# Reordering of ScalarE and VectorE work inside the blocked FFN gate/up turns

A Trainium2 kernel in raw Bass, reviewed for correctness before it was run.

## The reference

~~~python
import jax, jax.numpy as jnp
from jax import lax
import numpy as np
D_MODEL = 1024
BATCH = 1
SEQ = 512
DEPTH = 2
N_A_LAYERS = DEPTH // 2
N_B_LAYERS = DEPTH - N_A_LAYERS
EPS = 1e-5
N_MOD = 9
D_FF = 2816
FFN_HALF = 0.5
SSM_EXPAND = 2
D_INNER = SSM_EXPAND * D_MODEL
SSM_HEADDIM = 64
SSM_HEADS = D_INNER // SSM_HEADDIM
SSM_GROUPS = 8
SSM_STATE = 128
CONV_WIDTH = 4
CHUNK = 128
CONV_DIM = D_INNER + 2 * SSM_GROUPS * SSM_STATE
IN_PROJ_DIM = D_INNER + CONV_DIM + SSM_HEADS
ATT_HEADS = 16
KV_HEADS = 4
HEAD_DIM = 64
WINDOW = 128
kernel_name = "yoco_mamba2_swa_sink_macaron_adaln"
def rmsnorm(x, w):
    xf = x.astype(jnp.float32)
    y = xf * lax.rsqrt(jnp.mean(xf * xf, axis=-1, keepdims=True) + EPS)
    return (y * w.astype(jnp.float32)).astype(x.dtype)
def modulate(h, shift, scale):
    return h * (1 + scale[:, None, :]) + shift[:, None, :]
def swiglu(h, w_gu, w_down):
    g, u = jnp.split(h @ w_gu, 2, axis=-1)
    return (jax.nn.silu(g) * u) @ w_down
def causal_dwconv(u, w, b):
    y = lax.conv_general_dilated(u, w[:, None, :], window_strides=(1,),
                                 padding=[(CONV_WIDTH - 1, 0)],
                                 dimension_numbers=("NWC", "WIO", "NWC"),
                                 feature_group_count=u.shape[-1])
    return y + b
def ssd_scan(x, dt, A, Bm, Cm):
    b, l, h, p = x.shape
    g, n = Bm.shape[-2:]
    r = h // g
    nc = l // CHUNK
    X = (x * dt[..., None]).reshape(b, nc, CHUNK, g, r, p)
    a = jnp.moveaxis((dt * A).reshape(b, nc, CHUNK, g, r), 2, -1)
    a_cs = jnp.cumsum(a, axis=-1)
    Bc = Bm.reshape(b, nc, CHUNK, g, n)
    Cc = Cm.reshape(b, nc, CHUNK, g, n)
    idx = jnp.arange(CHUNK)
    causal = idx[:, None] >= idx[None, :]
    seg = a_cs[..., :, None] - a_cs[..., None, :]
    Lmat = jnp.exp(jnp.where(causal, seg, -jnp.inf))
    CB = jnp.einsum("bclgn,bcsgn->bcgls", Cc, Bc)
    y_diag = jnp.einsum("bcgrls,bcsgrp->bclgrp", CB[:, :, :, None] * Lmat, X)
    decay_to_end = jnp.exp(a_cs[..., -1:] - a_cs)
    chunk_states = jnp.einsum("bclgn,bcgrl,bclgrp->bcgrpn", Bc, decay_to_end, X)
    chunk_decay = jnp.exp(a_cs[..., -1])
    def step(state, inp):
        s_c, d_c = inp
        return state * d_c[..., None, None] + s_c, state
    init = jnp.zeros((b, g, r, p, n), jnp.float32)
    _, prev = lax.scan(step, init, (jnp.moveaxis(chunk_states, 1, 0),
                                    jnp.moveaxis(chunk_decay, 1, 0)))
    prev = jnp.moveaxis(prev, 0, 1)
    y_off = jnp.einsum("bclgn,bcgrpn,bcgrl->bclgrp", Cc, prev, jnp.exp(a_cs))
    return (y_diag + y_off).reshape(b, l, h, p)
def mamba2_mixer(h, w_in, conv_w, conv_b, dt_bias, a_log, d_skip, norm_w, w_out):
    b, l, _ = h.shape
    f32 = jnp.float32
    z, xbc, dt = jnp.split(h @ w_in, [D_INNER, D_INNER + CONV_DIM], axis=-1)
    xbc = jax.nn.silu(causal_dwconv(xbc, conv_w, conv_b))
    xs, Bm, Cm = jnp.split(xbc, [D_INNER, D_INNER + SSM_GROUPS * SSM_STATE], axis=-1)
    dt = jax.nn.softplus(dt.astype(f32) + dt_bias.astype(f32))
    A = -jnp.exp(a_log.astype(f32))
    xs_h = xs.astype(f32).reshape(b, l, SSM_HEADS, SSM_HEADDIM)
    y = ssd_scan(xs_h, dt, A,
                 Bm.astype(f32).reshape(b, l, SSM_GROUPS, SSM_STATE),
                 Cm.astype(f32).reshape(b, l, SSM_GROUPS, SSM_STATE))
    y = y + d_skip.astype(f32)[:, None] * xs_h
    y = y.reshape(b, l, D_INNER) * jax.nn.silu(z.astype(f32))
    yg = y.reshape(b, l, SSM_GROUPS, D_INNER // SSM_GROUPS)
    yg = yg * lax.rsqrt(jnp.mean(yg * yg, axis=-1, keepdims=True) + EPS)
    y = yg.reshape(b, l, D_INNER) * norm_w.astype(f32)
    return y.astype(h.dtype) @ w_out
def to_bands(t):
    b, l = t.shape[:2]
    nb = l // WINDOW
    blocks = t.reshape(b, nb, WINDOW, *t.shape[2:])
    prev = jnp.pad(blocks[:, :-1], ((0, 0), (1, 0)) + ((0, 0),) * (blocks.ndim - 2))
    return jnp.concatenate([prev, blocks], axis=2)
def shared_kv(x, norm_w, shift, scale, w_kv, b_kv):
    b, l, _ = x.shape
    h = modulate(rmsnorm(x, norm_w), shift, scale)
    k, v = jnp.split(h @ w_kv + b_kv, 2, axis=-1)
    k = k.reshape(b, l, KV_HEADS, HEAD_DIM)
    v = v.reshape(b, l, KV_HEADS, HEAD_DIM)
    return to_bands(k), to_bands(v)
def swa_sink_attention(h, k_band, v_band, w_q, b_q, sinks, w_o, b_o):
    b, l, _ = h.shape
    nb = l // WINDOW
    r = ATT_HEADS // KV_HEADS
    f32 = jnp.float32
    q = (h @ w_q + b_q).reshape(b, nb, WINDOW, KV_HEADS, r, HEAD_DIM)
    s = jnp.einsum("bnqkrd,bnskd->bkrnqs", q.astype(f32), k_band.astype(f32)) * HEAD_DIM ** -0.5
    qpos = jnp.arange(WINDOW)[:, None] + WINDOW
    kpos = jnp.arange(2 * WINDOW)[None, :]
    local = (kpos <= qpos) & (kpos > qpos - WINDOW)
    mask = local[None] & ((jnp.arange(nb)[:, None, None] > 0) | (kpos[None] >= WINDOW))
    logits = jnp.where(mask, s, -jnp.inf)
    sink = sinks.astype(f32).reshape(1, KV_HEADS, r, 1, 1)
    m = jnp.maximum(jnp.max(logits, axis=-1), sink)
    p = jnp.exp(logits - m[..., None])
    denom = jnp.sum(p, axis=-1) + jnp.exp(sink - m)
    probs = (p / denom[..., None]).astype(v_band.dtype)
    o = jnp.einsum("bkrnqs,bnskd->bnqkrd", probs, v_band)
    return o.reshape(b, l, ATT_HEADS * HEAD_DIM) @ w_o + b_o
def setup_inputs(seed: int = 0) -> dict:
    key = jax.random.key(seed)
    ks = jax.random.split(key, 32)
    f32 = jnp.float32
    nrm = lambda k, shape, s: jax.random.normal(k, shape, f32) * s
    D = D_MODEL
    dt0 = jnp.exp(jax.random.uniform(ks[10], (N_A_LAYERS, SSM_HEADS), f32,
                                     np.log(1e-3), np.log(1e-1)))
    dt_bias = dt0 + jnp.log(-jnp.expm1(-dt0))
    return {
        "x": nrm(ks[0], (BATCH, SEQ, D), 1.0),
        "c": nrm(ks[1], (BATCH, D), 1.0),
        "ffn_norm_w": 1.0 + nrm(ks[2], (DEPTH, 2, D), 0.02),
        "ffn_w_gu": nrm(ks[3], (DEPTH, 2, D, 2 * D_FF), D ** -0.5),
        "ffn_w_down": nrm(ks[4], (DEPTH, 2, D_FF, D), D_FF ** -0.5),
        "mod_w": nrm(ks[5], (DEPTH, D, N_MOD * D), 0.5 * D ** -0.5),
        "mod_b": nrm(ks[6], (DEPTH, N_MOD * D), 0.02),
        "mix_norm_w": 1.0 + nrm(ks[7], (DEPTH, D), 0.02),
        "ssm_w_in": nrm(ks[8], (N_A_LAYERS, D, IN_PROJ_DIM), D ** -0.5),
        "ssm_conv_w": nrm(ks[9], (N_A_LAYERS, CONV_WIDTH, CONV_DIM), CONV_WIDTH ** -0.5),
        "ssm_conv_b": nrm(ks[11], (N_A_LAYERS, CONV_DIM), 0.02),
        "ssm_dt_bias": dt_bias,
        "ssm_a_log": jnp.log(jax.random.uniform(ks[12], (N_A_LAYERS, SSM_HEADS), f32, 1.0, 16.0)),
        "ssm_d": 1.0 + nrm(ks[13], (N_A_LAYERS, SSM_HEADS), 0.1),
        "ssm_norm_w": 1.0 + nrm(ks[14], (N_A_LAYERS, D_INNER), 0.02),
        "ssm_w_out": nrm(ks[15], (N_A_LAYERS, D_INNER, D), D_INNER ** -0.5),
        "kv_norm_w": 1.0 + nrm(ks[16], (D,), 0.02),
        "kv_mod_w": nrm(ks[17], (D, 2 * D), 0.5 * D ** -0.5),
        "kv_mod_b": nrm(ks[18], (2 * D,), 0.02),
        "w_kv": nrm(ks[19], (D, 2 * KV_HEADS * HEAD_DIM), D ** -0.5),
        "b_kv": nrm(ks[20], (2 * KV_HEADS * HEAD_DIM,), 0.02),
        "attn_w_q": nrm(ks[21], (N_B_LAYERS, D, ATT_HEADS * HEAD_DIM), D ** -0.5),
        "attn_b_q": nrm(ks[22], (N_B_LAYERS, ATT_HEADS * HEAD_DIM), 0.02),
        "attn_sinks": nrm(ks[23], (N_B_LAYERS, ATT_HEADS), 0.5),
        "attn_w_o": nrm(ks[24], (N_B_LAYERS, ATT_HEADS * HEAD_DIM, D), (ATT_HEADS * HEAD_DIM) ** -0.5),
        "attn_b_o": nrm(ks[25], (N_B_LAYERS, D), 0.02),
        "final_norm_w": 1.0 + nrm(ks[26], (D,), 0.02),
    }
def reference(x, c, ffn_norm_w, ffn_w_gu, ffn_w_down, mod_w, mod_b, mix_norm_w,
              ssm_w_in, ssm_conv_w, ssm_conv_b, ssm_dt_bias, ssm_a_log, ssm_d,
              ssm_norm_w, ssm_w_out, kv_norm_w, kv_mod_w, kv_mod_b, w_kv, b_kv,
              attn_w_q, attn_b_q, attn_sinks, attn_w_o, attn_b_o, final_norm_w):
    c_act = jax.nn.silu(c)
    k_band = v_band = None
    for i in range(DEPTH):
        if i == N_A_LAYERS:
            kv_shift, kv_scale = jnp.split(c_act @ kv_mod_w + kv_mod_b, 2, axis=-1)
            k_band, v_band = shared_kv(x, kv_norm_w, kv_shift, kv_scale, w_kv, b_kv)
        mod = c_act @ mod_w[i] + mod_b[i]
        sh1, sc1, g1, shm, scm, gm, sh2, sc2, g2 = jnp.split(mod, N_MOD, axis=-1)
        h = modulate(rmsnorm(x, ffn_norm_w[i, 0]), sh1, sc1)
        x = x + FFN_HALF * g1[:, None, :] * swiglu(h, ffn_w_gu[i, 0], ffn_w_down[i, 0])
        h = modulate(rmsnorm(x, mix_norm_w[i]), shm, scm)
        if i < N_A_LAYERS:
            j = i
            y = mamba2_mixer(h, ssm_w_in[j], ssm_conv_w[j], ssm_conv_b[j], ssm_dt_bias[j],
                             ssm_a_log[j], ssm_d[j], ssm_norm_w[j], ssm_w_out[j])
        else:
            j = i - N_A_LAYERS
            y = swa_sink_attention(h, k_band, v_band, attn_w_q[j], attn_b_q[j],
                                   attn_sinks[j], attn_w_o[j], attn_b_o[j])
        x = x + gm[:, None, :] * y
        h = modulate(rmsnorm(x, ffn_norm_w[i, 1]), sh2, sc2)
        x = x + FFN_HALF * g2[:, None, :] * swiglu(h, ffn_w_gu[i, 1], ffn_w_down[i, 1])
    return rmsnorm(x, final_norm_w)
_drawn_inputs = setup_inputs
def setup_inputs(seed=0):
    import zlib
    import numpy as np
    out = dict(_drawn_inputs(seed))
    spreads = {}
    factors = {'ffn_norm_w': 8.0,
     'mix_norm_w': 6.58,
     'ssm_conv_b': 21.217,
     'ssm_d': 200.0,
     'ssm_norm_w': 26.613,
     'kv_norm_w': 21.356,
     'kv_mod_b': 8.0,
     'b_kv': 64.0,
     'attn_b_q': 8.0,
     'attn_sinks': 200.0,
     'attn_b_o': 64.0,
     'final_norm_w': 23.397}
    for name, (base, spread) in spreads.items():
        noise = np.random.default_rng([zlib.crc32(name.encode()), seed]).standard_normal(out[name].shape)
        drawn = base * np.exp(spread * noise) if base else spread * noise
        out[name] = __import__('jax').numpy.asarray(drawn.astype(out[name].dtype))
    for name, factor in factors.items():
        out[name] = (out[name] * factor).astype(out[name].dtype)
    return out
~~~

## The kernel before

This version passed the check below.

Parts that the change does not touch are left out, as marked.

~~~python
from contextlib import ExitStack
import concourse.bass as bass
from concourse import mybir
F32 = mybir.dt.float32
F32R = mybir.dt.float32r
ALU = mybir.AluOpType
ACT = mybir.ActivationFunctionType
AX = mybir.AxisListType
P = 128
D = 1024
T = 512
DT = D // P
FF = 2816
FT = FF // P
DIN = 2048
HEADS, GROUPS, HPG, HDIM = 32, 8, 4, 64
NCH = T // P
KV, QH = 4, 16
EPS = 1e-5
MASKED = -3.0e38
RING = 4
ONE = 1
SLAB = 8 * P
GU_SLABS = 2 * FT
DOWN_SPJ = 3
FFN_SLABS = GU_SLABS + DOWN_SPJ * DT
IN_SLABS = 6 * GROUPS
OUT_SLABS = 2 * DT
KV_SLABS = 4
Q_SLABS = DT
O_SLABS = DT
S_FFN0 = 0
S_IN = S_FFN0 + FFN_SLABS
S_OUT = S_IN + IN_SLABS
S_FFN1 = S_OUT + OUT_SLABS
S_KV = S_FFN1 + FFN_SLABS
S_FFN2 = S_KV + KV_SLABS
S_Q = S_FFN2 + FFN_SLABS
S_O = S_Q + Q_SLABS
S_FFN3 = S_O + O_SLABS
SLABS = S_FFN3 + FFN_SLABS
(M_SH1A, M_SC1A, M_G1A, M_SHMA, M_SCMA, M_GMA, M_SH2A, M_SC2A, M_G2A, M_KVSH, M_KVSC,
 M_SH1B, M_SC1B, M_G1B, M_SHMB, M_SCMB, M_GMB, M_SH2B, M_SC2B, M_G2B) = range(20)
NMOD = 20
MOD_FIRST = 2
MOD_GU = GU_SLABS // 8
MOD_DOWN = 4
MOD_FFN = MOD_GU + MOD_DOWN
COLS = {}
# ... lines 50 to 55 left out
NCOLS = _at
SSM_CONV = GROUPS * 4 * 5
NSSM = SSM_CONV + 16 + 16
NROWS_S = 2 * HEADS
NROWS_A = KV * HDIM + QH
FIRST_LINE = 1248
BLOCKED_FROM = {0: 4, 1: 4, 2: 2, 3: 3}
BLOCKED_TO = FT // 2 - 1
BLOCKED_FFN = sorted(BLOCKED_FROM)
BLOCKED_UP = {0: (), 1: (), 2: (3, 4, 5, 6, 7, 8), 3: (4, 5, 6, 7, 8)}
H = T // 2
HALF_SLAB = SLAB // 2
# ... lines 68 to 72 left out
def trunk(nc, w_stream, w_mod, w_first, w_dt, x_in, c_in, c_32_in, cols_in, ssm_cols_in, ssm_rows_in, att_rows_in, out):
    ctx = ExitStack()
    with ctx:
        def sem(name):
            return ctx.enter_context(nc.semaphore(name))
        def sb(stack, name, shape, dt=F32):
            return stack.enter_context(nc.sbuf_tensor(name, shape, dt))
# ... lines 80 to 165 left out
        bank = [ctx.enter_context(nc.psum_tensor(f"bank{i}", [P, T], F32)) for i in range(8)]
# ... lines 167 to 191 left out
        x_rows = nc.dram_tensor("x_rows", (P, DT * T), F32, kind="Internal").ap()
# ... lines 193 to 222 left out
        PAIR = 5
# ... lines 224 to 344 left out
        def first_norm_vector(dve):
# ... lines 346 to 392 left out
            for b in range(DT // 2):
# ... lines 394 to 405 left out
                if b == 1:
                    prep_lo(dve, 0, 2)
                    prep_lo(dve, 0, 3)
        def turn_over_scalar(act, st, hs, sh, hi, n1, late=False):
            def between(j):
                if j == 0 and late:
                    prep_hi(act, n1 // 4, 1)
                if j == 2 and late:
                    prep_hi(act, n1 // 4, 2)
                if j == 3 and st == PAIR:
# ... lines 416 to 418 left out
                if j == DT - 1:
                    if not late:
                        prep_hi(act, n1 // 4, 2)
                    prep_hi(act, n1 // 4, 3)
# ... lines 423 to 425 left out
            norm_scalar(act, hs, sh, hi, 1)
        def turn_over_vector(dve, st, hs, sh, hi, lo, n1, gate, late=False):
            def between(j):
                if j == 2 and late:
                    prep_lo(dve, n1 // 4, 1)
                if j == 2 and st == PAIR:
# ... lines 432 to 520 left out
        S_FFN = (S_FFN0, S_FFN1, S_FFN2, S_FFN3)
# ... lines 522 to 601 left out
        def turns_of(k, mod0, halved):
# ... lines 603 to 607 left out
            return turns
        def is_full(k, i):
            return i in BLOCKED_UP[k]
        def side(k, u, n):
# ... lines 612 to 618 left out
        def blocked_tensor(pe, k, n0, i):
# ... lines 620 to 641 left out
                if start:
                    pe.wait_ge(t_lo_ready, t0 + 2)
                block(p17, 1, 2, 0, t3_hi, t3_lo).then_inc(part_done, 1)
                pe.wait_ge(w_lo, n + 2 * u + 2)
                if start:
                    pe.wait_ge(t_lo_ready, t0 + 3)
                if start or u:
                    pe.wait_ge(a_ready, ONE + FT * k + 2 * i)
                block(p45, 1, 3, 0, t1_hi, t1_lo).then_inc(part_done, 1)
                pe.wait_ge(s_lo, 2 * m + 2)
                if start:
                    pe.wait_ge(t_lo_ready, t0 + 4)
                block(p45, 0, 1, u, t4_hi, t4_lo).then_inc(part_done, 1)
                block(p3, 0, 3, 1, h_hi[:, 4:8, half[1]], h_lo[:, 4:8, half[1]]).then_inc(slab_used, 2)
            tiles_of(0, blocked_before(k, i), start)
            if is_full(k, i):
                tiles_of(1, blocked_before(k, i, 1), False)
                return
            for u in range(2):
                pe.wait_ge(a_ready, ONE + FT * k + 2 * i - 1 + u)
                use_slab(pe, n // RING, 2 + u, up_bank[u][:, :], h_hi, h_lo)
        def hi_a1(act, k, n0, i, u):
            n = n0 + 4 * i
            act.wait_ge(raw_loaded[2 * u + 1], 16 * (n // RING) + 16)
            if i == BLOCKED_FROM[k]:
                act.wait_ge(slab_used, RING + n - 3)
            else:
                act.wait_ge(part_done, 6 * (blocked_before(k, i, u) - 1) + 2)
            nc.scalar.activation(w_hi_sb[:, 0, :], raw[:, 2 * u + 1, :], ACT.Copy).then_inc(s_hi, 1)
        def hi_a22(act, k, n0, i, u):
            n = n0 + 4 * i
            act.wait_ge(raw_loaded[2 * u], 16 * (n // RING) + 16)
            if i == BLOCKED_FROM[k]:
                act.wait_ge(slab_used, RING + n - 2)
            else:
                act.wait_ge(part_done, 6 * (blocked_before(k, i) - u if u else blocked_before(k, i - 1) + 1))
            w = slice(u * HALF_SLAB, (u + 1) * HALF_SLAB)
            nc.scalar.activation(w_hi_sb[:, 1, w], raw[:, 2 * u, HALF_SLAB:SLAB], ACT.Copy).then_inc(s_hi, 1)
        def hi_s(act, k, n0, i, u):
            m = blocked_before(k, i, u)
            act.wait_ge(s_sum, 3 * m + 2)
            if u or is_full(k, i - 1):
                act.wait_ge(part_done, 6 * (m - 1) + 4)
            else:
                act.wait_ge(slab_used, RING + n0 + 4 * i - 1)
            nc.scalar.activation(w_hi_sb[:, 2, :], raw[:, 2 * u, :], ACT.Copy).then_inc(w_hi, 1)
        def hi_x(act, k, n0, i, u):
            act.wait_ge(s_sum, 3 * blocked_before(k, i, u) + 3)
            act.wait_ge(slab_used, RING + n0 + 4 * i + 2 * u)
            nc.scalar.activation(w_hi_sb[:, 3, :], raw[:, 2 * u + 1, :], ACT.Copy).then_inc(w_hi, 1)
        def lo_a1(dve, k, i, u):
            dve.wait_ge(s_hi, 2 * blocked_before(k, i, u) + 1)
            nc.vector.tensor_tensor(w_lo_sb[:, 0, :], raw[:, 2 * u + 1, :], w_hi_sb[:, 0, :], ALU.subtract).then_inc(s_lo, 1)
        def lo_a22(dve, k, i, u):
            dve.wait_ge(s_hi, 2 * blocked_before(k, i, u) + 2)
            w = slice(u * HALF_SLAB, (u + 1) * HALF_SLAB)
            nc.vector.tensor_tensor(w_lo_sb[:, 1, w], raw[:, 2 * u, HALF_SLAB:SLAB], w_hi_sb[:, 1, w],
                                    ALU.subtract).then_inc(s_lo, 1)
        def lo_s(dve, k, n0, i, u):
            dve.wait_ge(w_hi, n0 + 4 * i + 2 * u + 1)
            nc.vector.tensor_tensor(w_lo_sb[:, 2, :], raw[:, 2 * u, :], w_hi_sb[:, 2, :], ALU.subtract).then_inc(w_lo, 1)
        def lo_x(dve, k, n0, i, u):
            dve.wait_ge(w_hi, n0 + 4 * i + 2 * u + 2)
            nc.vector.tensor_tensor(w_lo_sb[:, 3, :], raw[:, 2 * u + 1, :], w_hi_sb[:, 3, :], ALU.subtract).then_inc(w_lo, 1)
        def sum_s3(dve, k, n0, i, u):
            n = n0 + 4 * i
            dve.wait_ge(raw_loaded[2 * u], 16 * (n // RING) + 16)
            dve.wait_ge(raw_loaded[2 * u + 1], 16 * (n // RING) + 16)
            a21 = raw[:, 2 * u, 0:HALF_SLAB]
            nc.vector.tensor_tensor(a21, a21, raw[:, 2 * u + 1, 0:HALF_SLAB], ALU.subtract).then_inc(s_sum, 1)
        def sum_q(dve, k, i, u):
            m = blocked_before(k, i, u)
            dve.wait_ge(s_lo, 2 * m + 2)
            dve.wait_ge(s_sum, 3 * m + 1)
            a22 = raw[:, 2 * u, HALF_SLAB:SLAB]
            nc.vector.tensor_tensor(a22, a22, raw[:, 2 * u, 0:HALF_SLAB], ALU.subtract).then_inc(s_sum, 1)
        def sum_x(dve, k, i, u):
            dve.wait_ge(s_sum, 3 * blocked_before(k, i, u) + 2)
            a1 = raw[:, 2 * u + 1, :].rearrange("p (b w) -> p b w", b=2)
            q = raw[:, 2 * u, HALF_SLAB:SLAB].unsqueeze(1).broadcast_to([P, 2, HALF_SLAB])
            nc.vector.tensor_tensor(a1, a1, q, ALU.subtract).then_inc(s_sum, 1)
        def token_whole(dve, k):
            t0 = BLOCKED_FFN.index(k)
            dve.wait_ge(x_put, 32 * (t0 + 1))
            dve.wait_ge(h_lo_ready, (h_before[0] + 8, h_before[2] + 16, h_before[4] + 8, h_before[6] + 16)[k])
            for q in range(0, DT, 2):
                nc.vector.tensor_tensor(x[:, q:q + 2, :], h_hi[:, q:q + 2, :], h_lo[:, q:q + 2, :], ALU.add).then_inc(t_sum, 1)
        def token_sums(dve, k):
            t0 = 8 * BLOCKED_FFN.index(k)
            dve.wait_ge(t_sum, t0 + 4)
            nc.vector.tensor_tensor(b11, b12, b11, ALU.subtract).then_inc(t_sum, 1)
            dve.wait_ge(t_sum, t0 + 5)
            nc.vector.tensor_tensor(b12, b12, b22, ALU.add).then_inc(t_sum, 1)
            dve.wait_ge(t_sum, t0 + 6)
            nc.vector.tensor_tensor(b22, b22, b11, ALU.add).then_inc(t_sum, 1)
            dve.wait_ge(t_sum, t0 + 7)
            nc.vector.tensor_tensor(b21, b21, b22, ALU.subtract).then_inc(t_sum, 1)
        def token_hi(act, k, n):
            act.wait_ge(t_sum, 8 * BLOCKED_FFN.index(k) + (7, 6, 5, 8)[n])
            to, at = ((t2_hi, b22), (t3_hi, b12), (t1_hi, b11), (t4_hi, b21))[n]
            nc.scalar.activation(to, at, ACT.Copy).then_inc(t_hi_ready, 1)
        def token_lo(dve, k, n):
            dve.wait_ge(t_hi_ready, 4 * BLOCKED_FFN.index(k) + n + 1)
            to, at, hi = ((t2_lo, b22, t2_hi), (t3_lo, b12, t3_hi), (t1_lo, b11, t1_hi), (t4_lo, b21, t4_hi))[n]
            nc.vector.tensor_tensor(to, at, hi, ALU.subtract).then_inc(t_lo_ready, 1)
        def keep_first(act, k, i, u):
            act.wait_ge(part_done, 6 * blocked_before(k, i, u) + 1)
            if i > BLOCKED_FROM[k] and k < 2:
                act.wait_ge(a_lo_ready, ONE + FT * k + 2 * i - 1)
            elif i > BLOCKED_FROM[k] and same_before(k, i, u) >= 0:
                act.wait_ge(joined, 5 * same_before(k, i, u) + 1)
            nc.scalar.activation(side(k, u, 1), bank[4 * u][:, half[0]], ACT.Copy).then_inc(part_kept, 1)
        def join(dve, k, n0, i, u, n):
            m, parts = blocked_before(k, i, u), parts_of(u)
            p17, p26, p45, p3 = bank[4 * u:4 * u + 4]
            def pair_of(ps):
                return ps[:, :].rearrange("p (b t) -> p b t", b=2)
            def twice(part):
                return part.unsqueeze(1).broadcast_to([P, 2, H])
            if n == 0:
                dve.wait_ge(part_kept, m + 1)
                dve.wait_ge(part_done, 6 * m + 3)
                op = nc.vector.tensor_tensor(parts[:, 0:2, :], pair_of(p26), twice(side(k, u, 1)), ALU.add)
            elif n == 1:
                dve.wait_ge(part_done, 6 * m + 4)
                dve.wait_ge(joined, 5 * m + 1)
                op = nc.vector.tensor_tensor(side(k, u, 0), p17[:, half[1]], parts[:, 1, :], ALU.add)
            elif n == 2:
                dve.wait_ge(part_done, 6 * m + 6)
                dve.wait_ge(joined, 5 * m + 2)
                op = nc.vector.tensor_tensor(parts[:, 1, :], p45[:, half[1]], parts[:, 1, :], ALU.add)
            elif n == 3:
                op = nc.vector.tensor_tensor(parts[:, 2:4, :], pair_of(p45), twice(side(k, u, 0)), ALU.add)
            else:
                dve.wait_ge(slab_used, RING + n0 + 4 * i + 2 * u + 2)
                dve.wait_ge(joined, 5 * m + 3)
                op = nc.vector.tensor_tensor(parts[:, 1, :], p3[:, half[0]], parts[:, 1, :], ALU.add)
            op.then_inc(joined, 1)
        def silu_parts(act, k, i):
            act.wait_ge(joined, 5 * blocked_before(k, i) + 5)
            nc.scalar.activation(gate_parts[:, :, :], gate_parts[:, :, :], ACT.Silu).then_inc(part_silu, 1)
        def times_up(dve, k, n0, i, u):
            dve.wait_ge(part_silu, gates_before(k, i) + 1)
            dve.wait_ge(slab_used, RING + n0 + 4 * i + 3 + u)
            nc.vector.tensor_tensor(up_parts[:, 2 * u:2 * u + 2, :], gate_parts[:, 2 * u:2 * u + 2, :],
                                    up_bank[u][:, :].rearrange("p (b t) -> p b t", b=2), ALU.mult).then_inc(a_ready, 1)
        def times_hi(act, k, i, u):
            f = 2 * i + u
            act.wait_ge(a_ready, ONE + FT * k + f + 1)
            nc.scalar.activation(a_hi[:, f, :].rearrange("p (b t) -> p b t", b=2), up_parts[:, 2 * u:2 * u + 2, :],
                                 ACT.Copy).then_inc(a_hi_ready, 1)
        def times_lo(dve, k, i, u):
            f = 2 * i + u
            dve.wait_ge(a_hi_ready, FT * k + f + 1)
            nc.vector.tensor_tensor(a_lo[:, f, :].rearrange("p (b t) -> p b t", b=2), up_parts[:, 2 * u:2 * u + 2, :],
                                    a_hi[:, f, :].rearrange("p (b t) -> p b t", b=2), ALU.subtract).then_inc(a_lo_ready, 1)
        def pair_times(dve, k, i):
            dve.wait_ge(part_silu, gates_before(k, i) + 1)
            dve.wait_ge(joined, 5 * blocked_before(k, i, 1) + 5)
            nc.vector.tensor_tensor(up_parts[:, :, :], up_parts[:, :, :], gate_parts[:, :, :], ALU.mult).then_inc(a_ready, 2)
        def pair_of_tiles(a, i):
            return a[:, 2 * i:2 * i + 2, :].rearrange("p a (b t) -> p (a b) t", b=2)
        def pair_hi(act, k, i):
            act.wait_ge(a_ready, ONE + FT * k + 2 * i + 2)
            nc.scalar.activation(pair_of_tiles(a_hi, i), up_parts[:, :, :], ACT.Copy).then_inc(a_hi_ready, 2)
        def pair_lo(dve, k, i):
            dve.wait_ge(a_hi_ready, FT * k + 2 * i + 2)
            nc.vector.tensor_tensor(pair_of_tiles(a_lo, i), up_parts[:, :, :], pair_of_tiles(a_hi, i),
                                    ALU.subtract).then_inc(a_lo_ready, 2)
        def blocked_scalar(act, k, n0, i):
            b4, start, more = n0 // RING + i, i == BLOCKED_FROM[k], is_blocked(k, i + 1)
            if not start:
                hi_x(act, k, n0, i, 0)
                if is_full(k, i - 1):
                    keep_first(act, k, i, 0)
                    pair_hi(act, k, i - 1)
                else:
                    times_hi(act, k, i - 1, 1)
            if start or not is_full(k, i - 1):
                keep_first(act, k, i, 0)
            if start:
                act.wait_ge(a_ready, ONE + FT * k + 2 * i)
                nc.scalar.activation(a_hi[:, 2 * i - 1, :], tmp[:, 1, :], ACT.Copy).then_inc(a_hi_ready, 1)
                hi_x(act, k, n0, i, 0)
                token_hi(act, k, 3)
            if is_full(k, i):
                hi_a1(act, k, n0, i, 1)
                hi_a22(act, k, n0, i, 1)
                hi_s(act, k, n0, i, 1)
                hi_x(act, k, n0, i, 1)
                keep_first(act, k, i, 1)
                silu_parts(act, k, i)
                hi_a1(act, k, n0, i + 1, 0)
                hi_a22(act, k, n0, i + 1, 0)
                hi_s(act, k, n0, i + 1, 0)
                return
            act.wait_ge(part_done, 6 * blocked_before(k, i) + 4)
            prep_hi(act, b4, 2)
            if more:
                hi_a1(act, k, n0, i + 1, 0)
                hi_a22(act, k, n0, i + 1, 0)
            act.wait_ge(slab_used, RING + n0 + 4 * i + 2)
            prep_hi(act, b4, 3)
            silu_parts(act, k, i)
            if more:
                hi_s(act, k, n0, i + 1, 0)
            else:
                prep_hi(act, b4, 4)
                prep_hi(act, b4, 5)
            times_hi(act, k, i, 0)
            if not more:
                times_hi(act, k, i, 1)
        def blocked_vector(dve, k, n0, i, blocks):
            b4, start, more = n0 // RING + i, i == BLOCKED_FROM[k], is_blocked(k, i + 1)
            if start:
                dve.wait_ge(a_hi_ready, FT * k + 2 * i)
                nc.vector.tensor_tensor(a_lo[:, 2 * i - 1, :], tmp[:, 1, :], a_hi[:, 2 * i - 1, :],
                                        ALU.subtract).then_inc(a_lo_ready, 1)
                lo_x(dve, k, n0, i, 0)
                token_lo(dve, k, 3)
            elif is_full(k, i - 1):
                join(dve, k, n0, i - 1, 1, 4)
                lo_x(dve, k, n0, i, 0)
                pair_times(dve, k, i - 1)
                pair_lo(dve, k, i - 1)
            else:
                times_up(dve, k, n0, i - 1, 1)
                lo_x(dve, k, n0, i, 0)
                times_lo(dve, k, i - 1, 1)
            if not start:
                blocks(0)
            if is_full(k, i):
                sum_s3(dve, k, n0, i, 1)
                join(dve, k, n0, i, 0, 0)
                lo_a1(dve, k, i, 1)
                lo_a22(dve, k, i, 1)
                join(dve, k, n0, i, 0, 1)
                sum_q(dve, k, i, 1)
                sum_x(dve, k, i, 1)
                lo_s(dve, k, n0, i, 1)
                join(dve, k, n0, i, 0, 2)
                join(dve, k, n0, i, 0, 3)
                join(dve, k, n0, i, 0, 4)
                sum_s3(dve, k, n0, i + 1, 0)
                lo_x(dve, k, n0, i, 1)
                join(dve, k, n0, i, 1, 0)
                lo_a1(dve, k, i + 1, 0)
                lo_a22(dve, k, i + 1, 0)
                join(dve, k, n0, i, 1, 1)
                sum_q(dve, k, i + 1, 0)
                sum_x(dve, k, i + 1, 0)
                lo_s(dve, k, n0, i + 1, 0)
                join(dve, k, n0, i, 1, 2)
                join(dve, k, n0, i, 1, 3)
                return
            join(dve, k, n0, i, 0, 0)
            join(dve, k, n0, i, 0, 1)
            prep_lo(dve, b4, 2)
            if more:
                sum_s3(dve, k, n0, i + 1, 0)
                lo_a1(dve, k, i + 1, 0)
            blocks(0 if start else 1)
            join(dve, k, n0, i, 0, 2)
            join(dve, k, n0, i, 0, 3)
            join(dve, k, n0, i, 0, 4)
            if more:
                lo_a22(dve, k, i + 1, 0)
                sum_q(dve, k, i + 1, 0)
            prep_lo(dve, b4, 3)
            if more:
                sum_x(dve, k, i + 1, 0)
            else:
                prep_lo(dve, b4, 4)
                prep_lo(dve, b4, 5)
            blocks(1 if start else 2)
            times_up(dve, k, n0, i, 0)
            if more:
                lo_s(dve, k, n0, i + 1, 0)
            if start:
                blocks(2)
            times_lo(dve, k, i, 0)
            blocks(3)
            if not more:
                times_up(dve, k, n0, i, 1)
                times_lo(dve, k, i, 1)
        def ffn_tensor(pe, k, n0, hs, st, mod0=None, halved=False):
            def turn(i, v, part, first=False):
                b4 = n0 // 4 + i
                ready = lambda j: pe.wait_ge(h_lo_ready, h_before[hs] + j + 1)
                if first and k == 0:
                    first_quad(pe)
                    pe.wait_ge(a_ready, ONE + 1)
                    return
                if first:
                    for hf in range(2):
                        for u in range(2):
                            use_pair_half(pe, b4, 2 * u, bank[2 * u:2 * u + 2], h_hi, h_lo, hf,
                                          ready if u == 0 else None, st - 1 if hf == u == 0 else None)
                    pe.wait_ge(a_ready, ONE + FT * k + 1)
                    return
                for u in range(2):
                    use_pair(pe, b4, 2 * u, bank[2 * u:2 * u + 2], h_hi, h_lo, ready if u == 0 and not halved else None)
            if k in BLOCKED_FROM:
                for i, v, part, first in turns_of(k, mod0, halved):
                    if is_blocked(k, i):
                        blocked_tensor(pe, k, n0, i)
                        continue
                    if i == BLOCKED_TO:
                        pe.wait_ge(joined, 5 * blocked_before(k, i))
                    turn(i, v, part, first)
            else:
                ffn_turns(pe, mod0, turn, halved)
            project_tensor(pe, n0 + GU_SLABS, FT, DOWN_SPJ, a_hi, a_lo,
                           lambda f: pe.wait_ge(a_lo_ready, ONE + FT * k + f + 1), st, 3)
        def ffn_scalar(act, k, n0, st, mod0=None, halved=False, last=False, between=None):
            def turn(i, v, part, first=False):
                b4 = n0 // 4 + i
                def preps(u):
                    prep_hi(act, b4, 2 * u + 2)
                    prep_hi(act, b4, 2 * u + 3)
                def leave(u, kept=False):
                    f = 2 * i + u
                    act.wait_ge(slab_used, RING + 4 * b4 + 2 * u + 1)
                    act.wait_ge(a_ready, ONE + FT * k + f)
                    nc.scalar.activation(tmp[:, 0, :], bank[2 * u][:, :], ACT.Silu).then_inc(silu_done, 1)
                    if kept:
                        return
                    act.wait_ge(a_ready, ONE + FT * k + f + 1)
                    nc.scalar.activation(a_hi[:, f, :], tmp[:, 1, :],
                                         ACT.Copy).then_inc(a_hi_ready, 1)
                if first:
                    preps(1)
                    leave(0)
                    leave(1)
                elif k in BLOCKED_FROM and i == BLOCKED_FROM[k] - 1:
                    preps(0)
                    leave(0)
                    hi_a1(act, k, n0, i + 1, 0)
                    hi_a22(act, k, n0, i + 1, 0)
                    for n in range(3):
                        token_hi(act, k, n)
                    leave(1, True)
                    hi_s(act, k, n0, i + 1, 0)
                else:
                    preps(0)
                    leave(0)
                    preps(1)
                    leave(1)
            silu_tables()
            if k in BLOCKED_FROM:
                for i, v, part, first in turns_of(k, mod0, halved):
                    if is_blocked(k, i):
                        blocked_scalar(act, k, n0, i)
                    else:
                        turn(i, v, part, first)
            else:
                ffn_turns(act, mod0, turn, halved)
            if between is not None:
                between()
            project_scalar(act, n0 + GU_SLABS, DOWN_SPJ, st, last)
        def ffn_vector(dve, k, n0, g, st, mod0, cols_before, halved=False, last=False, between=None):
            silu_before = FT * k - sum(2 * (BLOCKED_TO - BLOCKED_FROM[q]) for q in BLOCKED_FFN if q < k)
            def turn(i, v, part, first=False):
                b4 = n0 // 4 + i
                def blocks(u):
                    if v is not None:
                        for q in range(2):
                            mod_block(dve, v, 4 * part + 2 * u + q)
                def preps(u, with_blocks):
                    for q in range(2):
                        if with_blocks and v is not None:
                            mod_block(dve, v, 4 * part + 2 * u + q)
                        prep_lo(dve, b4, 2 * u + 2 + q)
                def leave(u, kept=False):
                    f = 2 * i + u
                    less = 2 * (BLOCKED_TO - BLOCKED_FROM[k]) if k in BLOCKED_FROM and f >= 2 * BLOCKED_TO else 0
                    dve.wait_ge(silu_done, silu_before - less + f + 1)
                    dve.wait_ge(slab_used, RING + 4 * b4 + 2 * u + 2)
                    dve.wait_ge(a_lo_ready, ONE + FT * k + f)
                    nc.vector.tensor_tensor(tmp[:, 1, :], tmp[:, 0, :], bank[2 * u + 1][:, :],
                                            ALU.mult).then_inc(a_ready, 1)
                    if kept:
                        return
                    dve.wait_ge(a_hi_ready, FT * k + f + 1)
                    nc.vector.tensor_tensor(a_lo[:, f, :], tmp[:, 1, :], a_hi[:, f, :],
                                            ALU.subtract).then_inc(a_lo_ready, 1)
                if first:
                    preps(1, False)
                    leave(0)
                    blocks(0)
                    leave(1)
                    blocks(1)
                elif k in BLOCKED_FROM and i == BLOCKED_FROM[k] - 1:
                    preps(0, True)
                    if mod0 is None:
                        token_sums(dve, k)
                    leave(0)
                    sum_s3(dve, k, n0, i + 1, 0)
                    lo_a1(dve, k, i + 1, 0)
                    lo_a22(dve, k, i + 1, 0)
                    sum_q(dve, k, i + 1, 0)
                    sum_x(dve, k, i + 1, 0)
                    for n in range(3):
                        token_lo(dve, k, n)
                    blocks(1)
                    leave(1, True)
                    lo_s(dve, k, n0, i + 1, 0)
                else:
                    preps(0, True)
                    if k in BLOCKED_FROM and i == BLOCKED_FROM[k] - 2 - int(mod0 is not None):
                        token_whole(dve, k)
                    if k in BLOCKED_FROM and i == BLOCKED_FROM[k] - 2 and mod0 is not None:
                        token_sums(dve, k)
                    leave(0)
                    preps(1, True)
                    leave(1)
                if part == 1:
                    mod_collect(dve, v)
            if k in BLOCKED_FROM:
                for i, v, part, first in turns_of(k, mod0, halved):
                    if is_blocked(k, i):
                        blocked_vector(dve, k, n0, i, lambda q: None if v is None else mod_block(dve, v, 4 * part + q))
                        if part == 1:
                            mod_collect(dve, v)
                        continue
                    turn(i, v, part, first)
            else:
                ffn_turns(dve, mod0, turn, halved)
            dve.wait_ge(mod_col, g + 1)
            nc.vector.tensor_scalar(gate_col[:, :], mod[:, g, :], 0.5, None, ALU.mult).then_inc(col_step, 1)
            dve.wait_ge(col_step, cols_before + 1)
            if between is not None:
                between()
            if k in BLOCKED_FROM:
                dve.wait_ge(x_back, 32 * (BLOCKED_FFN.index(k) + 1))
            project_vector(dve, n0 + GU_SLABS, DOWN_SPJ, lambda j: gate_col[:, j:j + 1], st, last, down_mod(mod0))
        wdt_split, dtp_done, soft_act, soft_dve, dec_done = (
            sem("wdt_split"), sem("dtp_done"), sem("soft_act"), sem("soft_dve"), sem("dec_done"))
        ssm_consts = sem("ssm_consts")
        z_read, conv_init, conv_step = sem("z_read"), sem("conv_init"), sem("conv_step")
        silu_x, silu_z = sem("silu_x"), sem("silu_z")
        from_mid_ready = sem("from_mid_ready")
        acs_ready, sums_turned, rows_ready, rows_stored = (
            sem("acs_ready"), sem("sums_turned"), sem("rows_ready"), sem("rows_stored"))
        ends_ready, ends_spread, cd_ready = sem("ends_ready"), sem("ends_spread"), sem("cd_ready")
        first_sums, sums_loaded, decays_loaded = sem("first_sums"), sem("sums_loaded"), sem("decays_loaded")
        turned, fall_ready, el_ready, xd_ready = sem("turned"), sem("fall_ready"), sem("el_ready"), sem("xd_ready")
        g_ready, mixed, y_done, st_done, state_ready = (
            sem("g_ready"), sem("mixed"), sem("y_done"), sem("st_done"), sem("state_ready"))
        state_step, y_step = sem("state_step"), sem("y_step")
        gate_ready, gsq_ready, gsum_ready, gstat_done, grs_step = (
            sem("gate_ready"), sem("gsq_ready"), sem("gsum_ready"), sem("gstat_done"), sem("grs_step"))
        ones_r_ready, gsum_hi, gsum_lo = sem("ones_r_ready"), sem("gsum_hi"), sem("gsum_lo")
        yn_ready, y_hi_ready, y_lo_ready = sem("yn_ready"), sem("y_hi_ready"), sem("y_lo_ready")
        cb = bank[4][:, 3 * P:4 * P]
        chunk = [slice(c * P, (c + 1) * P) for c in range(NCH)]
        last_group = GROUPS - 1
        sums_rows = nc.dram_tensor("sums_rows", (NCH, GROUPS, HPG * P), F32, kind="Internal").ap()
        decay_rows = nc.dram_tensor("decay_rows", (GROUPS, NCH * HPG * P), F32, kind="Internal").ap()
# ... lines 1101 to 1253 left out
        SOFT_A = 17
# ... lines 1255 to 1658 left out
        UNITS = 2 * DT
        EARLY = 6
# ... lines 1661 to 1664 left out
        def att_tensor(pe):
# ... lines 1666 to 1755 left out
            LATE = (4, 5, 0, 1, 2, 3)
# ... lines 1757 to 1856 left out
        PREP_AT = {0: 6, 2: 7, 3: 8, 4: 9, 6: 10, 8: 11, 11: 12, 14: 13}
        def att_vector(dve):
# ... lines 1859 to 1934 left out
            for j in range(EARLY):
                if j % 2:
                    dve.wait_ge(slab_used, RING + S_O + EARLY // 2 + j // 2 + 1)
                else:
                    dve.wait_ge(late_done, j // 2 + 1)
                late = bank[4 + j] if j < 2 else bank[j - 2]
                nc.vector.scalar_tensor_tensor(x[:, j, :], late[:, :], mod[:, M_GMB, j:j + 1], x[:, j, :],
                                               ALU.mult, ALU.add).then_inc(x_ready, 1)
                if j:
# ... lines 1944 to 1956 left out
        def _(sp):
# ... lines 1958 to 1998 left out
            def slabs_and_mods(k, n0, m0, made):
                def gu_turn(i, blocks):
                    for u in range(2):
                        for q in range(2):
                            load_slab(sp, 4 * i + (n0 + 2 * u + q), (n0 + 2 * u + q) % RING)
                            if blocks:
                                load_mod(sp, 4 * i + (m0 - 4 + 2 * u + q), q)
                            if i == BLOCKED_TO and u == 0 and q == 1:
# ... lines 2007 to 2110 left out
        def _(act):
# ... lines 2112 to 2136 left out
            ffn_scalar(act, 0, S_FFN0, 1, mods0, halved=True, between=lambda: wdt_scalar(act))
            turn_over_scalar(act, 1, 1, M_SHMA, h_hi, S_IN, late=True)
            ssm_scalar(act)
            turn_over_scalar(act, 2, 2, M_SH2A, h_hi, S_FFN1)
            ffn_scalar(act, 1, S_FFN1, 3, mods1, halved=True)
            turn_over_scalar(act, 3, 3, M_KVSH, hkv_hi, S_KV, late=True)
            kv_scalar(act)
            ffn_scalar(act, 2, S_FFN2, 4)
            turn_over_scalar(act, 4, 5, M_SHMB, h_hi, S_Q, late=True)
            att_scalar(act)
            turn_over_scalar(act, 5, 6, M_SH2B, h_hi, S_FFN3)
# ... lines 2148 to 2152 left out
        def _(dve):
# ... lines 2154 to 2157 left out
            gate = gate_col[:, DT - 1:DT]
            turn_over_vector(dve, 1, 1, M_SHMA, h_hi, h_lo, S_IN, gate, late=True)
            ssm_vector(dve)
            columns_vector(dve, 4, M_SC2A, col("nw_ffn1"))
            turn_over_vector(dve, 2, 2, M_SH2A, h_hi, h_lo, S_FFN1, mod[:, M_GMA, DT - 1:DT])
            ffn_vector(dve, 1, S_FFN1, M_G2A, 3, mods1, 4, halved=True)
            columns_vector(dve, 6, M_KVSC, col("nw_kv"))
            turn_over_vector(dve, 3, 3, M_KVSH, hkv_hi, hkv_lo, S_KV, gate, late=True)
            kv_vector(dve)
            ffn_vector(dve, 2, S_FFN2, M_G1B, 4, None, 7)
            columns_vector(dve, 9, M_SCMB, col("nw_mix1"))
            turn_over_vector(dve, 4, 5, M_SHMB, h_hi, h_lo, S_Q, gate, late=True)
            att_vector(dve)
            columns_vector(dve, 10, M_SC2B, col("nw_ffn3"))
# ... lines 2172 to 2261 left out
def kernel(**inputs):
# ... lines 2263 to 2267 left out
    args = [nc.dram_tensor(n, a.shape, mybir.dt.from_np(a.dtype), kind="ExternalInput").ap() for n, a in arrays.items()]
    out = nc.dram_tensor("trunk_out", (P, DT, T), F32, kind="ExternalOutput").ap()
# ... lines 2270 to 2274 left out
~~~

## The change

The change shortens the critical path through the blocked (seven-product) gate and up turns. Between two full turns, ScalarE and VectorE split the next tile's A1 weights before finishing the previous pair's high/low split, so TensorE gets its next operand sooner. In the first blocked turn of FFNs 0 and 1, all five joins and the last up-slab preparation come before the next turn's weight sums, and the modulation blocks fill the later gaps. The arithmetic is meant to be unchanged; only the issue order within each engine moves.

~~~diff
--- before.py
+++ after.py
@@ -813,8 +813,10 @@
             if not start:
                 hi_x(act, k, n0, i, 0)
                 if is_full(k, i - 1):
                     keep_first(act, k, i, 0)
+                    if is_full(k, i):
+                        hi_a1(act, k, n0, i, 1)
                     pair_hi(act, k, i - 1)
                 else:
                     times_hi(act, k, i - 1, 1)
             if start or not is_full(k, i - 1):
@@ -824,9 +826,10 @@
                 nc.scalar.activation(a_hi[:, 2 * i - 1, :], tmp[:, 1, :], ACT.Copy).then_inc(a_hi_ready, 1)
                 hi_x(act, k, n0, i, 0)
                 token_hi(act, k, 3)
             if is_full(k, i):
-                hi_a1(act, k, n0, i, 1)
+                if not is_full(k, i - 1):
+                    hi_a1(act, k, n0, i, 1)
                 hi_a22(act, k, n0, i, 1)
                 hi_s(act, k, n0, i, 1)
                 hi_x(act, k, n0, i, 1)
                 keep_first(act, k, i, 1)
@@ -836,13 +839,17 @@
                 hi_s(act, k, n0, i + 1, 0)
                 return
             act.wait_ge(part_done, 6 * blocked_before(k, i) + 4)
             prep_hi(act, b4, 2)
-            if more:
+            late = start and k < 2
+            if more and not late:
                 hi_a1(act, k, n0, i + 1, 0)
                 hi_a22(act, k, n0, i + 1, 0)
             act.wait_ge(slab_used, RING + n0 + 4 * i + 2)
             prep_hi(act, b4, 3)
+            if late:
+                hi_a1(act, k, n0, i + 1, 0)
+                hi_a22(act, k, n0, i + 1, 0)
             silu_parts(act, k, i)
             if more:
                 hi_s(act, k, n0, i + 1, 0)
             else:
@@ -862,19 +869,23 @@
             elif is_full(k, i - 1):
                 join(dve, k, n0, i - 1, 1, 4)
                 lo_x(dve, k, n0, i, 0)
                 pair_times(dve, k, i - 1)
-                pair_lo(dve, k, i - 1)
             else:
                 times_up(dve, k, n0, i - 1, 1)
                 lo_x(dve, k, n0, i, 0)
                 times_lo(dve, k, i - 1, 1)
-            if not start:
+            if not (start and k < 2):
                 blocks(0)
             if is_full(k, i):
                 sum_s3(dve, k, n0, i, 1)
-                join(dve, k, n0, i, 0, 0)
-                lo_a1(dve, k, i, 1)
+                if is_full(k, i - 1):
+                    lo_a1(dve, k, i, 1)
+                    join(dve, k, n0, i, 0, 0)
+                    pair_lo(dve, k, i - 1)
+                else:
+                    join(dve, k, n0, i, 0, 0)
+                    lo_a1(dve, k, i, 1)
                 lo_a22(dve, k, i, 1)
                 join(dve, k, n0, i, 0, 1)
                 sum_q(dve, k, i, 1)
                 sum_x(dve, k, i, 1)
@@ -894,14 +905,33 @@
                 join(dve, k, n0, i, 1, 2)
                 join(dve, k, n0, i, 1, 3)
                 return
             join(dve, k, n0, i, 0, 0)
+            if is_full(k, i - 1):
+                pair_lo(dve, k, i - 1)
             join(dve, k, n0, i, 0, 1)
             prep_lo(dve, b4, 2)
+            if start and k < 2:
+                for n in range(2, 5):
+                    join(dve, k, n0, i, 0, n)
+                prep_lo(dve, b4, 3)
+                sum_s3(dve, k, n0, i + 1, 0)
+                lo_a1(dve, k, i + 1, 0)
+                lo_a22(dve, k, i + 1, 0)
+                sum_q(dve, k, i + 1, 0)
+                blocks(0)
+                sum_x(dve, k, i + 1, 0)
+                times_up(dve, k, n0, i, 0)
+                blocks(1)
+                lo_s(dve, k, n0, i + 1, 0)
+                times_lo(dve, k, i, 0)
+                blocks(2)
+                blocks(3)
+                return
             if more:
                 sum_s3(dve, k, n0, i + 1, 0)
                 lo_a1(dve, k, i + 1, 0)
-            blocks(0 if start else 1)
+            blocks(1)
             join(dve, k, n0, i, 0, 2)
             join(dve, k, n0, i, 0, 3)
             join(dve, k, n0, i, 0, 4)
             if more:
@@ -912,14 +942,12 @@
                 sum_x(dve, k, i + 1, 0)
             else:
                 prep_lo(dve, b4, 4)
                 prep_lo(dve, b4, 5)
-            blocks(1 if start else 2)
+            blocks(2)
             times_up(dve, k, n0, i, 0)
             if more:
                 lo_s(dve, k, n0, i + 1, 0)
-            if start:
-                blocks(2)
             times_lo(dve, k, i, 0)
             blocks(3)
             if not more:
                 times_up(dve, k, n0, i, 1)
~~~

## The check

The check is the build for the chip, then a run in the instruction-level simulator with its race detector on. The run must end, and the outputs must be finite and agree with the reference within bounds. The ways it can end:

A. it passes
B. a data race: two accesses to the same memory (SBUF, PSUM or DRAM) that nothing orders, a PSUM bank conflict among them
C. a semaphore race: a wait that different increments can meet, or an increment or clear that is not ordered with a wait and can change what the wait sees
D. deadlock or hang: instructions wait on each other for ever, whether the build finds the cycle, the simulator stops, or the run times out
E. NaN or inf turns up in an output or on the way
F. wrong values: finite, but they differ from the reference by more than the check allows
G. a read of memory that was never written or still holds another tile's data, or an access out of bounds
H. the build refuses the kernel: no space, an operand or instruction that the hardware rules do not allow, or a check of the builder such as low-precision accumulation
I. the chip stops the program with an error

## The review, before the run

**Semaphore counts.** Relative order is kept within every counter.
- `s_hi` and `s_lo` still see A1 then A22 per tile.
- `s_sum` still sees S3, Q, X, and `joined` still runs 0 to 4 per tile.
- `w_hi` and `w_lo` still see up slab 2, up slab 3, S, X. The late `hi_a1`/`hi_a22` touch only `s_hi`.
- `a_ready`, `a_hi_ready` and `a_lo_ready` keep their order.

No threshold changes meaning.

**First blocked turn, k < 2.**
- Joins 2 to 4 need only TensorE's tile (i,0), which needs `lo_x(i,0)` and `token_lo(3)`. Both come earlier.
- `prep_hi(3)` waits on the same `slab_used` value as join 4.
- `sum_s3(i+1,0)` already stood ahead of `blocks(0)` in the old order. The demand on slab and modulation loads before that block is therefore not new.
- `silu_parts` needs join 4, which VectorE now reaches before `lo_a1`. No cycle appears.
- `sum_q` keeps its `s_lo` and `s_sum` waits, and `sum_x` keeps its `s_sum` wait. The rewrites of `raw` stay ordered.
- `times_up` still follows join 3 through `joined` and `part_silu`.

**`blocks(0)` for k ≥ 2.** FFN 2 passes `None` for modulation. The 18 remaining vectors fill FFNs 0 and 1 at nine each, so the call does nothing here.

**ScalarE between full turns.** `hi_a1(i,1)` waits for `part_done` 6m+2 of tile (i,0), which by the visible waits needs nothing from `pair_hi(i-1)`. Slot 0 of `w_hi_sb` and `w_lo_sb` is free at that count. No deadlock was found.

**`up_parts`.** `pair_lo(i-1)` now reads it after join (i,0,0). The next writer in a full turn is join (i,1,0). Before it, `sum_q(i,1)` waits for `s_lo` from `lo_a22(i,1)`, which is issued after `pair_lo`. In turn 9, join 2 waits for join 1, which also follows `pair_lo`. Both are ordered.

**`gate_parts`, the least trusted place.** `pair_times(i-1)` reads all of `gate_parts`. Join (i,0,0) writes `parts[:, 0:2, :]`, which for u = 0 is `gate_parts[:, 0:2, :]`.

In the old order `pair_lo(i-1)` stood between them. Its wait `a_hi_ready >= FT*k + 2*i` (called with i-1) needs `pair_hi`, which waits for the `a_ready` increment of `pair_times`. That proved the read complete before the write.

The new order removes this link. The waits between the two are now:
- `raw_loaded`, from DMA;
- `s_hi` from `hi_a1(i,1)`, which ScalarE now issues before `pair_hi`;
- `part_kept` from `keep_first(i,0)`, also before `pair_hi`;
- `part_done` 6m+3 from TensorE. The visible wait on `a_ready` is guarded by `if start or u`, so it does not apply to a non-start u = 0 tile, and it comes after block 3 anyway.

None of these follows completion of `pair_times`. For k = 2 this affects turns 4 to 9, and for k = 3 turns 5 to 9. In turn 9, with no modulation blocks, `pair_times(8)` and join (9,0,0) are adjacent on VectorE.

Only VectorE's queue order remains. The kernel elsewhere does not rely on that for a write after a read:
- `sum_q` waits on VectorE's own `s_lo` before overwriting the A22 that `lo_a22` read.
- `leave` waits on VectorE's own `a_lo_ready` before rewriting `tmp[:, 1, :]`.
- The second step of `token_sums` waits for the first, which had only read `b12`.

These waits suggest the detector demands completion, not queue order. If it accepts queue order for this hazard, the version passes, because values in the simulator would still be right.

**Numerics, shapes, PSUM.** No operand, shape or bank changes. `lo_a1(i,1)` may release TensorE into banks 4 to 7 sooner, but the joins of (i-1,1) precede it.

Chances: A 0.29, B 0.62, C 0.02, D 0.04, E 0.005, F 0.015, G 0.005, H 0.004, I 0.001.

Forecast: B

## The result

The version failed with a data race.

~~~text
RaceCondition: Single-core race (core 0)
WRITE(tmp) without proper synchronization with prior op READ(tmp) which is DVE instruction #1307, but this WRITE is only synchronized with DVE instructions through #1305.
Prior Instruction I-6914 : DVE TensorTensor out=[dt.float32@up_parts_set:[[1024, 128], [1, 1024]]] in=[dt.float32@up_parts_set:[[1024, 128], [1, 1024]], dt.float32@tmp_set:[[1024, 128], [1, 1024]]] op=AluOpType.mult  update:S[a_ready]+=2
Current Instruction I-6922 : DVE TensorTensor wait:S[part_done]>=93 out=[dt.float32@tmp_set:[[1024, 128], [1, 512]]] in=[dt.float32@bank1_set:[[512, 128], [1, 512]], dt.float32@side_parts_set+256:[[1024, 128], [0, 2], [1, 256]]] op=AluOpType.add  update:S[joined]++1
~~~

## The repair

A later version passed the same check. Against the failing version:

~~~diff
--- before.py
+++ after.py
@@ -755,18 +755,20 @@
             m, parts = blocked_before(k, i, u), parts_of(u)
             p17, p26, p45, p3 = bank[4 * u:4 * u + 4]
             def pair_of(ps):
                 return ps[:, :].rearrange("p (b t) -> p b t", b=2)
             def twice(part):
                 return part.unsqueeze(1).broadcast_to([P, 2, H])
             if n == 0:
                 dve.wait_ge(part_kept, m + 1)
                 dve.wait_ge(part_done, 6 * m + 3)
+                if u == 0 and is_full(k, i - 1):
+                    dve.wait_ge(a_ready, ONE + FT * k + 2 * i)
                 op = nc.vector.tensor_tensor(parts[:, 0:2, :], pair_of(p26), twice(side(k, u, 1)), ALU.add)
             elif n == 1:
                 dve.wait_ge(part_done, 6 * m + 4)
                 dve.wait_ge(joined, 5 * m + 1)
                 op = nc.vector.tensor_tensor(side(k, u, 0), p17[:, half[1]], parts[:, 1, :], ALU.add)
             elif n == 2:
                 dve.wait_ge(part_done, 6 * m + 6)
                 dve.wait_ge(joined, 5 * m + 2)
                 op = nc.vector.tensor_tensor(parts[:, 1, :], p45[:, half[1]], parts[:, 1, :], ALU.add)
~~~

## Why

The prior instruction in the message is `pair_times`. It multiplies into `up_parts`, reads all 1024 columns of `tmp_set`, and is the only printed line with `.then_inc(a_ready, 2)`. The current one is `join` with `n == 0`. It reads `bank1` and a broadcast half of `side_parts`, writes 512 columns of `tmp_set`, and raises `joined`. So `gate_parts` lies in the storage that the tool calls `tmp`.

The wait `part_done>=93` places the trip. Join 0 waits for `6 * m + 3`, so m = 15. `BLOCKED_FROM` is 4 for FFNs 0 and 1 and `BLOCKED_TO` is 10, with no full turns, which makes 6 + 6 = 12 tiles. In FFN 2, turn 2 is tile 12, full turn 3 is tiles 13 and 14, and turn 4 opens with tile 15. This takes `blocked_before` as a tile count, as its uses imply. The pair is therefore `pair_times(dve, 2, 3)` and `join(dve, 2, n0, 4, 0, 0)`.

Before the change `pair_lo(dve, k, i - 1)` stood between the two. Its wait on `a_hi_ready` needed `pair_hi`, and `pair_hi` waits on `a_ready` for the increments of `pair_times`. That chain proved the read of `gate_parts` complete.

The change cut the chain in two places. On VectorE, `pair_lo` moved behind join 0. On ScalarE, `hi_a1(act, k, n0, i, 1)` moved ahead of `pair_hi`. The second matters because VectorE now runs `lo_a1(dve, k, i, 1)` before join 0. Had `hi_a1` stayed behind `pair_hi`, the `s_hi` wait there would still have implied `pair_times` (by reading, not run).

What is left (`raw_loaded`, `s_hi`, `part_kept`, `part_done`) carries no completion of `pair_times`. TensorE's wait on `a_ready` is guarded by `if start or u`, and it follows the fourth block, while join 0 needs only the third.

The instruction numbers fit. `pair_times` itself waits on `joined` for join 4 of the previous tile. After that join come `lo_x` and then `pair_times`. If each tensor operation takes one number, these are #1305, #1306 and #1307. The message does not name #1305, so this is only a match.

The repair adds `dve.wait_ge(a_ready, ONE + FT * k + 2 * i)` to join 0 when `u == 0 and is_full(k, i - 1)`. For k = 2, i = 4 the value is 1 + 44 + 8 = 53, the same count that `pair_hi` waits for, reached by `pair_times` of turn 3. The write now waits for the read to complete, so this is a cure. It cannot block for ever, since `pair_times` stands earlier in the same queue.

The guard covers turns 4 to 9 of FFN 2 and 5 to 9 of FFN 3. In turn 9, by reading, the `pair_lo` move alone opens the gap, because the early `hi_a1` is guarded by `is_full(k, i)`. The message names only the turn 4 pair.

The reordering in the first blocked turn for `k < 2` has nothing to do with the fault. The repair leaves it unchanged and the version passes.

## On a chip

Nothing shown settles whether a chip would be harmed. The Trainium skill's page "VectorE: DVE Perf Modes" measures stale data for a same-engine read after a write, and says one intervening operation removes it; this is a write after a read, with `sum_s3` and `lo_a1` between in the flagged trip. Wrong values look unlikely there by reading, and no result is shown for turn 9, where the two are adjacent.

## The review in hindsight

The review was right in letter and place. The deciding step was asking what `pair_lo(i-1)` had been ordering besides its own operands: "The new order removes this link." It then went through each remaining wait and noted that `keep_first` and the moved `hi_a1` both precede `pair_hi`, and that TensorE's `a_ready` wait does not apply at a non-start `u == 0` tile.

The one open question was whether the detector accepts queue order on one engine for a write after a read. The review answered it from the kernel's own habits, such as `sum_q` waiting on VectorE's own `s_lo`. The message confirms that reading.

One thing it left unsaid is that, by reading and with `lo_a1` now ahead of join 0, turns 4 to 8 of FFN 2 and 5 to 8 of FFN 3 need both moves for the race, while turn 9 needs only the `pair_lo` move. It listed them together. This does not alter the forecast.

## What to carry to other kernels

When an instruction is moved later in a hand-synchronised queue, list every hazard that its waits had been covering, not just those on its own operands. Here the `a_hi_ready` wait of `pair_lo` was also the proof that an earlier read of another buffer had finished. Do the same on the producing engine, since moving `hi_a1` ahead of `pair_hi` weakened what its semaphore implied. In this run the detector did not take program order on the VectorE queue as ordering a write after a read, so check that the later write has a wait that follows the reader's completion.
